# A change to a kernel

A Trainium2 kernel in raw Bass. Each change is traced through the code before it is run; then its result is given, and at the end why.

## The inputs

From the reference program:

~~~python
D_MODEL = 1024
BATCH = 1
SEQ = 2048
DEPTH = 1
CTX_LEN = 256
GRID_W = 64
D_MIX = D_MODEL
HEAD_DIM = 64
D_POOL = D_MIX // 4
D_RWKV = (D_MIX - D_POOL) // 2
D_HGRN = D_MIX - D_POOL - D_RWKV
POOL_WINDOWS = (2, 4, 8, 16)
N_POOL_GROUPS = len(POOL_WINDOWS)
POOL_GROUP = D_POOL // N_POOL_GROUPS
H_RWKV = D_RWKV // HEAD_DIM
H_HGRN = D_HGRN // HEAD_DIM
LORA_W = 64
LORA_A = 64
N_DIR = 2
HGRN_CHUNK = 32
D_RWKV_IN = 3 * D_RWKV + N_DIR * (LORA_W + LORA_A)
D_IN = D_POOL + D_RWKV_IN + 2 * D_HGRN + N_DIR * D_HGRN + D_MIX
ALPHA = float((2 * DEPTH) ** 0.25)
BETA = float((8 * DEPTH) ** -0.25)
LN_EPS = 1e-5
GN_EPS = 64e-5
RMS_EPS = 1e-6
DEPTH_2 = 2
INNER = D_MODEL
A_WIDTH = INNER // 2
B_WIDTH = INNER - A_WIDTH
B_HEADS = B_WIDTH // HEAD_DIM
B_KV_HEADS = B_HEADS // 4
KV_WIDTH = B_KV_HEADS * HEAD_DIM
CONV_WIDTH = 31
Q_BLOCK = 128
ROPE_THETA = 10000.0
C_WIDTH = INNER // 2
C_GROUPS = 4
C_GROUP_DIM = C_WIDTH // C_GROUPS
D_WIDTH = INNER - C_WIDTH
NA_ROWS = 8
def setup_inputs(seed=0):
    out = dict(first_inputs(seed))
    for name, value in second_inputs(seed + 1).items():
        if name != "x":
            out[name + "_2"] = value
    return out
def setup_inputs(seed=0):
    import zlib
    import numpy as np
    out = dict(_drawn_inputs(seed))
    spreads = {}
    factors = {'ctx': 3.826,
     'c_ctx': 3.764,
     'mod_b': 3.835,
     'pool_scale': 4.452,
     'rwkv_w_up': 3.406,
     'rwkv_a0': 8.0,
     'rwkv_gn_g': 7.727,
     'rwkv_gn_b': 8.0,
     'hgrn_norm_g': 7.279,
     'ln_b': 2.872,
     'ctx_2': 4.484,
     'ab_b_ada_2': 8.0,
     'ab_norm_g_2': 8.0,
     'ab_conv_b_2': 8.0,
     'ab_ln_g_2': 8.0,
     'ab_ln_b_2': 8.0,
     'ab_q_norm_g_2': 8.0,
     'ab_k_norm_g_2': 8.0,
     'cd_b_ada_2': 8.0,
     'cd_norm_g_2': 6.981,
     'cd_rpb_2': 8.0}
    for name, (base, spread) in spreads.items():
        noise = np.random.default_rng([zlib.crc32(name.encode()), seed]).standard_normal(out[name].shape)
        drawn = base * np.exp(spread * noise) if base else spread * noise
        out[name] = jnp.asarray(drawn.astype(out[name].dtype))
    for name, factor in factors.items():
        out[name] = (out[name] * factor).astype(out[name].dtype)
    return out
~~~

## The kernel

This version passes the check below. Parts that the changes do not touch are left out, as marked.

~~~python
from contextlib import ExitStack
import numpy as np
import concourse.bass as bass
from concourse import mybir
from concourse.alu_op_type import AluOpType as ALU
F32 = mybir.dt.float32
F32R = mybir.dt.float32r
ACT = mybir.ActivationFunctionType
AX = mybir.AxisListType.X
ds = bass.ds
P = 128
D = 1024
KT = D // P
SEQ = 2048
CTX = 256
T = SEQ + CTX
NT = 512
HD = 64
# ... lines 19 to 26 left out
    def sb(self, name, shape, dt=F32):
        return self.ctx.enter_context(self.nc.sbuf_tensor(f"{self.name}_{name}", list(shape), dt))
    def banks(self, n):
        return [self.ctx.enter_context(self.nc.psum_tensor(f"{self.name}_bank{i}", [P, NT], F32)) for i in range(n)]
    def sem(self, name):
        self.all_sems.append(self.nc.alloc_semaphore(f"{self.name}_{name}"))
        return self.all_sems[-1]
    def sems(self, name, n):
        return [self.sem(f"{name}{i}") for i in range(n)]
class Chain:
    def __init__(self, eng, sem):
        self.eng, self.sem, self.done, self.base, self.n = eng, sem, 0, 0, 0
    def body(self, i, per):
        self.per, self.base, self.n = per, self.done + i * per, 0
    def end(self, count):
        assert self.n == self.per, (self.n, self.per)
        self.done += count * self.per
        self.base, self.n = self.done, 0
    def __call__(self, ins):
        ins.then_inc(self.sem, 1)
        self.n += 1
        self.eng.wait_ge(self.sem, self.base + self.n)
# ... lines 49 to 116 left out
def project_rwkv(nc, s, hT, wv, out, chunks_lat, first_part, row0, shift, w0, w_up, a0, a_up, k_k, k_a, r_k, head_ones, seg, R, E, bonusT, saved):
    W = 2 * P
    NI = MT_R * CH // 2
    ITEMS = [divmod(i, CH // 2) for i in range(NI)]
    TILES = [row0 + 9, row0 + 10] + [row0 + x for m in range(MT_R) for x in (m, 3 + m, 6 + m)]
# ... lines 122 to 124 left out
    LEAD = 6
    CHUNKS = chunks_lat + [(SEQ, CTX)]
    NO = 3
# ... lines 128 to 150 left out
    sg, cum, t2 = ([s.sb(f"{x}{d}", [P, W]) for d in range(2)] for x in ("sg", "cum", "t2"))
# ... lines 152 to 156 left out
    eps_col, sgm = s.sb("eps", [P, 1]), s.sb("sgm", [P, W])
    side = [s.ctx.enter_context(nc.psum_tensor(f"{s.name}_side{x}", [P, NT], F32)) for x in range(3)]
    const_in, eps_set, prm_ready = s.sem("const_in"), s.sem("eps_set"), s.sem("prm_ready")
    raw_in, lora_in, padded, step, fronted = (s.sem(x) for x in ("raw_in", "lora_in", "padded", "step", "fronted"))
    kk_ready, sq_ready, xw_ready, tw_ready, saved_out = (s.sem(x) for x in ("kk_ready", "sq_ready", "xw_ready", "tw_ready", "saved_out"))
    side_full, root, gates, cum_ready, exps = (s.sem(x) for x in ("side_full", "root", "gates", "cum_ready", "exps"))
    arrays_ready, stored, bon_ready, bon_full, bon_sum, bon_out = (
        s.sem(x) for x in ("arrays_ready", "stored", "bon_ready", "bon_full", "bon_sum", "bon_out"))
    def halves(x):
        return x[:].rearrange("p (c t) -> p c t", t=P)
# ... lines 167 to 461 left out
def norm_project(nc, name, x_lat, x_ctx, mod, gain, w, out, groups, ident, eps, later=(), conv=None, rwkv=None):
    NLAT, NCTX = SEQ // P, CTX // P
    TILES = [(x_lat, n, 0, n * P) for n in range(NLAT)] + [(x_ctx, n, 1, SEQ + n * P) for n in range(NCTX)]
    N = len(TILES)
    MC = 384
    PIECES = [(l, c * MC) for l in range(len(later)) for c in range(3 * D // MC)][:12]
    NX = 2 if later else 3
    CHUNKS = [(c * NT, NT) for c in range(SEQ // NT)] + [(SEQ, CTX)]
    with ExitStack() as ctx:
# ... lines 471 to 481 left out
        if later:
# ... lines 483 to 486 left out
            NO = 1
        else:
            weights = weight_tiles()
            w_sb, w_part, w_full, w_high, w_split = weights
            NO = 3
# ... lines 492 to 504 left out
            idn = s1.sb("idn", [P, P])
# ... lines 506 to 518 left out
                w_sb, eo = [hf[0]], [s1.sb("eo", [P, NT])]
# ... lines 520 to 533 left out
            const_in, fac_ready, chain = s1.sem("const_in"), s1.sem("fac_ready"), s1.sem("chain")
# ... lines 535 to 823 left out
        if conv:
            conv_w, conv_b, conv_out = conv
            K, R, HALF = conv_w.shape[0], conv_w.shape[0] // 2, SEQ // 2
# ... lines 827 to 842 left out
        with nc.Block() as block:
# ... lines 844 to 965 left out
            def _(act):
                def store_chunk(k):
                    n, c = divmod(k, 5)
                    t0, cnt = CHUNKS[c]
# ... lines 970 to 1001 left out
def out_project(nc, name, yT, zT, w, parts, kind, gain, bias):
# ... lines 1003 to 1005 left out
    with ExitStack() as ctx:
# ... lines 1007 to 1035 left out
        with nc.Block() as block:
# ... lines 1037 to 1086 left out
            def _(pe):
                def products(u, k):
                    for h in range(2):
                        mm = split_product(nc, ps[2 * u + h][:], [a[:, k, :] for a in m_part[u]],
                                           [a[:, k, h * NT:(h + 1) * NT] for a in w_part], k == 0, k == KT - 1)
                    return mm
# ... lines 1093 to 1118 left out
            def _(dve):
                link = Chain(dve, chain)
# ... lines 1121 to 1172 left out
class Pooling:
    ROWS, W = SEQ // HD, HD
# ... lines 1175 to 1177 left out
        self.nc, self.PT, self.w, self.scale, self.inv_count, self.yT = nc, PT, w, scale, inv_count, yT
# ... lines 1179 to 1183 left out
        self.zeroed, self.const_in, self.u_in = s.sem("zeroed"), s.sem("const_in"), s.sems("u_in", 2)
# ... lines 1185 to 1202 left out
    def vector(self, dve):
        link = Chain(dve, self.chain)
# ... lines 1205 to 1242 left out
D_R = 384
MT_R = D_R // P
CH = T // P
# ... lines 1246 to 1251 left out
def rwkv_scan(nc, R, E, masks, levels, eye, ident, YR):
    C = HD
    NG = MT_R
    NU = 2 * NG
    NCX, NLT = CTX // P, SEQ // P
    NS = NCX + NLT
    LV = 6
# ... lines 1259 to 1261 left out
    CHUNKS = [slice(c * C, (c + 1) * C) for c in range(2)]
    LANES = [(cp, h) for h in range(2) for cp in range(2)]
    PHASES = [(w, b) for b in range(1, LV) for w in "zn"] + [("x", 0), ("p", 0), ("f", 0), ("s", 0)]
    AHEAD = {1: 0, 3: 1, 5: 2, 7: 3, 9: 4, 10: 5}
    PRODS, EVACS = 15, 14
    with ExitStack() as ctx:
# ... lines 1268 to 1271 left out
        W = [[s.sb(f"W{b}{g}", [P, 2, 2, P]) for g in range(NG)] for b in range(2)]
# ... lines 1273 to 1277 left out
        mk = s.sb("mk", [P, 2, 5, C])
        lv = s.sb("lv", [P, 2, LV, P])
        ey = s.sb("ey", [P, P])
        idn = s.sb("idn", [P, P])
# ... lines 1282 to 1286 left out
        const_in, zeroed = s.sem("const_in"), s.sem("zeroed")
# ... lines 1288 to 1303 left out
        with nc.Block() as block:
# ... lines 1305 to 1479 left out
            def _(act):
                act.wait_ge(const_in, 16 * 5)
                def front(k, b, u):
                    act.wait_ge(tl_full, k * (2 * NU) + (b * NU + u + 1))
                    nc.scalar.copy(TK[b][u // 2][:, K_AL:K_V + 1, u % 2, :], tb[:]).then_inc(tl_done, 1)
                def phase(k, b, emit, w, lev, g):
                    made = k * (2 * PRODS) + b * PRODS
                    if w == "z":
                        act.wait_ge(prod[g], made + 2 * lev - 1)
                        n = 2 if lev == 1 else 1
                        nc.scalar.copy(TK[b][g][:, K_Z:K_Z + n, :, :].rearrange("p a u t -> p (a u t)"), db[g][:, 0:n * 2 * P]).then_inc(evac[g], 1)
# ... lines 1491 to 1493 left out
                    elif w == "p":
                        act.wait_ge(prod[g], made + 13)
                        nc.scalar.copy(GY[g][:].rearrange("p c u a k -> p c (u a k)"), gram[:, :, 0:2 * P]).then_inc(gy_done[g], 1)
# ... lines 1497 to 1500 left out
            def _(dve):
# ... lines 1502 to 1504 left out
                def front(k, b, u):
# ... lines 1506 to 1509 left out
                    nc.vector.tensor_tensor(dst, src, mk[:, u % 2, :, :].unsqueeze(1).broadcast_to([P, 2, 5, C]), ALU.mult).then_inc(m4_done, 1)
                def phase(k, b, emit, w, lev, g):
                    made = k * (2 * PRODS) + b * PRODS
                    d = db[g]
                    if w == "n":
                        dve.wait_ge(prod[g], made + 2 * lev)
                        lo = 0 if lev < LV - 1 else 1
                        wt = W[b][g][:, :, lo:, :]
                        nc.vector.tensor_tensor(wt, wt, d[:].rearrange("p (u a t) -> p u a t", u=2, a=2)[:, :, lo:, :], ALU.subtract).then_inc(evac[g], 1)
# ... lines 1519 to 1534 left out
                        if n and emit:
                            dve.wait_ge(y_out[g], k * 64 + (b - 1) * 32)
                            st = nc.vector.tensor_tensor(Y[g][:], d[:, 0:2 * P].rearrange("p (u c t) -> p u c t", u=2, c=2),
                                                         GY[g][:, :, :, 1, :].rearrange("p c u t -> p u c t"), ALU.add)
                        st.then_inc(evac[g], 1)
# ... lines 1540 to 1546 stand in the diff
    HU = HALF // P
    PHASES = [(m, d) for m in range(MT_R) for d in range(2)]
    NP = len(PHASES)
    WALK = [sorted(range(CH), key=lambda c: step_of(d, c)) for d in range(2)]
    NU = NP * CH
    ORDER = ((0, 1), (1, 0))
# ... lines 1553 to 1568 stand in the diff
        S = [s.sb(f"S{u}", [P, HD]) for u in range(6)]
        Y = [s.sb(f"Y{u}", [P, HALF]) for u in range(2)]
        sc = [ctx.enter_context(nc.psum_tensor(f"hg_sc{u}", [P, 2, NT], F32)) for u in range(2)]
# ... lines 1572 to 1581 stand in the diff
        y_kept, y_added, y_out = s.sem("y_kept"), s.sem("y_added"), s.sems("y_out", 2)
        def runs(d):
# ... lines 1584 to 1590 stand in the diff
            return p, n, m, d, WALK[d][n]
        def latents(g):
            p, n = divmod(g, CH)
            return p * NLT + max(0, n - NCX) if g > 0 else 0
        def side(a, j):
            x = (a + j) % 2
            return slice(x * HD, (x + 1) * HD)
        def spot(a, j):
            x = a * PAIRS + j // 2
            return slice(x * HD, (x + 1) * HD)
        with nc.Block() as block:
            @block.sync
# ... lines 1603 to 1613 stand in the diff
                    sp.dma_start(q[m % 2][:], PT[m * P + q0:m * P + q0 + P, 0:SEQ]).then_inc(qv_in[m % 2], 16)
                    sp.dma_start(v[m % 2][:], PT[m * P + i0:m * P + i0 + P, :]).then_inc(qv_in[m % 2], 16)
                load_z(0)
                load_qv(0)
                sp.dma_start(mk[:], masks).then_inc(const_in, 16)
                sp.dma_start(idn[:], ident).then_inc(const_in, 16)
                sp.dma_start(ones[:], head_ones).then_inc(const_in, 16)
                load_z(1)
                for p, (m, d) in enumerate(PHASES):
# ... lines 1623 to 1625 left out
                        load_qv(m + 1)
                    for w, t0 in enumerate(runs(d) if d else ()):
                        sp.wait_ge(y_added, m * NLT + (w + 1) * HU)
                        sp.dma_start(YH[m * P:(m + 1) * P, t0:t0 + HALF], Y[t0 // HALF][:]).then_inc(y_out[t0 // HALF], 16)
                for w in range(2):
# ... lines 1631 to 1663 stand in the diff
                    pool.wait_ge(k_ready, p + 1)
# ... lines 1665 to 1712 stand in the diff
                        act.wait_ge(y_prod, latents(g - NK + 1))
                    act.wait_ge(t_prod, g + 1)
                    nc.scalar.copy(KI[g % NK][:].rearrange("p a t -> p (a t)"), tb[g % 2][:, 0:3 * P]).then_inc(t_evac, 1)
                def keep(g):
                    p, n, m, d, c = unit(g)
                    w = c // HU
                    act.wait_ge(y_prod, latents(g + 1))
                    if c % HU == 0:
# ... lines 1721 to 1802 stand in the diff
                    dve.wait_ge(sc_prod, g + 1)
# ... lines 1804 to 1810 stand in the diff
                        x = nc.vector.scalar_tensor_tensor(new[:], S[(2 * g + i) % 6][:], ec[p % 2][:, at:at + 1], kv, ALU.mult, ALU.add)
                    x.then_inc(states, 1)
                def mask(g):
                    p, n, m, d, c = unit(g)
                    if g >= 2:
                        dve.wait_ge(y_prod, latents(g - 1))
                    pattern = mk[:, d:d + 1, :].broadcast_to([P, 2, MC])
                    nc.vector.tensor_tensor(PR[g % 2][:], sc[g % 2][:, :, 0:MC], pattern, ALU.mult).then_inc(pr_ready, 1)
                def add(g):
                    p, n, m, d, c = unit(g)
                    t = c * P % HALF
                    out = Y[c // HU][:, t:t + P].rearrange("p (a t) -> p a t", a=2)
                    if n == NCX:
                        dve.wait_ge(same_added, 2 * (m + 1))
                    dve.wait_ge(y_prod, latents(g + 1))
                    nc.vector.tensor_tensor(out, yb[:, :, 0:HD], out, ALU.add).then_inc(y_added, 1)
                def times_v(p, i):
                    m = PHASES[p][0]
                    t = slice(i * NT, (i + 1) * NT)
                    dve.wait_ge(same_prod, 4 * m + i + 1)
                    nc.vector.tensor_tensor(k[p % 2][:, t], yb[:, i % 2, :], v[m % 2][:, t], ALU.mult).then_inc(same_evac, 1)
                def add_same(p, w):
                    m = PHASES[p][0]
# ... lines 1834 to 1884 stand in the diff
                        chunk, ra = slice(c * P + a * HD, c * P + (a + 1) * HD), slice(a * HD, (a + 1) * HD)
                        nc.tensor.matmul(tb[g % 2][ra, 0:P], ke[p % 2][:, chunk], idn[:], start=True, stop=True)
                    for a in range(2):
                        chunk = slice(c * P + a * HD, c * P + (a + 1) * HD)
                        for x in range(2):
                            last = nc.tensor.matmul(tb[g % 2][x * HD:(x + 1) * HD, (1 + a) * P:(2 + a) * P], v[m % 2][:, chunk], idn[:], start=True, stop=True)
                    last.then_inc(t_prod, 1)
                def front(g):
# ... lines 1893 to 1896 left out
                        pe.wait_ge(pr_ready, latents(g - 1))
                    for a in range(2):
                        for h in range(2):
                            ra, rh = slice(a * HD, (a + 1) * HD), slice(h * HD, (h + 1) * HD)
                            last = nc.tensor.matmul(sc[g % 2][rh, a, MC:MC + HD], KI[g % NK][ra, 0, rh], KI[g % NK][ra, 1 + a, rh], start=True, stop=True)
# ... lines 1902 to 1908 stand in the diff
                                    rh = slice(h * HD, (h + 1) * HD)
                                    t = (c * P + a * HD) % HALF
                                    tl = slice(t, t + HD)
                                    last = nc.tensor.matmul(sc[g % 2][side(a, j), h, spot(a, j)], LVL[w][rh, j, tl], LVL[w][rh, j, tl], start=True, stop=True)
                    last.then_inc(sc_prod, 1)
# ... lines 1914 to 1920 stand in the diff
                        pe.wait_ge(same_evac, 4 * (m + 1))
                    elif m:
                        pe.wait_ge(y_added, m * NLT)
                    for i, a in enumerate(ORDER[d]):
# ... lines 1925 to 1928 left out
                def back(g):
# ... lines 1930 to 1937 left out
                    last.then_inc(y_prod, 1)
                def same(p, i):
                    m = PHASES[p][0]
                    if i < 2:
                        pe.wait_ge(same_ready, m + 1)
                        pe.wait_ge(y_kept, (m + 1) * NLT)
# ... lines 1944 to 1965 left out
def head_norm(nc, name, items, mean_ones, gather, spread, rope=None, before=None, later=None):
    with ExitStack() as ctx:
        s = Scope(nc, ctx, name)
        WMAX = max(it["w"] for it in items)
        NI, SLOTS, W, NG = len(items), 3, SEQ // 8, 8
# ... lines 1971 to 1973 left out
        for it in items:
            if not any(it["gain"] is x for x in gains):
                gains.append(it["gain"])
        which = [next(j for j, x in enumerate(gains) if x is it["gain"]) for it in items]
# ... lines 1978 to 1989 left out
        MC = 384
# ... lines 1991 to 1998 left out
        const_in, set_up, folded = s.sem("const_in"), s.sem("set_up"), s.sem("folded")
# ... lines 2000 to 2002 left out
        spreaded, scaled, normed, turned, rotated, partial = (s.sem(n) for n in ("spread", "scaled", "normed", "turned", "rotated", "partial"))
# ... lines 2004 to 2006 left out
        def count(n, key):
# ... lines 2008 to 2010 left out
        with nc.Block() as block:
# ... lines 2012 to 2064 left out
            def _(dve):
                def add(n):
                    it, u = items[n], n % SLOTS
                    if it["b"] is not None:
                        dve.wait_ge(a_in[u], 16 * loads(n))
                        nc.vector.tensor_tensor(a[u][:, 0:it["w"]], a[u][:, 0:it["w"]], b[u][:, 0:it["w"]], ALU.add).then_inc(sums, 1)
# ... lines 2071 to 2079 left out
                def scale(n):
# ... lines 2081 to 2200 left out
class Conformer:
    CHUNKS = [(c * NT, NT) for c in range(4)] + [(SEQ, CTX)]
# ... lines 2203 to 2218 left out
        for c, (t0, n) in enumerate(self.CHUNKS):
# ... lines 2220 to 2297 left out
    def gate(self, act, c):
# ... lines 2299 to 2304 left out
        t0 = self.CHUNKS[c][0]
# ... lines 2306 to 2334 left out
def attention(nc, QK, VT, ident, tops, yT, row0):
    NK = T // P
    SC = HD ** -0.5
    BLOCKS = [(kv, pair, c * NT, NT, range(NK)) for kv in range(2) for pair in range(2) for c in range(SEQ // NT)]
# ... lines 2339 to 2342 left out
    TILES = [sum(len(x[4]) for x in BLOCKS[:b]) for b in range(NB + 1)]
    TOPS = []
    for b, (_, _, q0, nq, _) in enumerate(BLOCKS):
# ... lines 2346 to 2366 left out
        for n, part in enumerate(parts if b + 1 < NB else ()):
# ... lines 2368 to 2372 left out
    with ExitStack() as ctx:
        s = Scope(nc, ctx, "at")
        idn, one = s.sb("idn", [P, P]), s.sb("one", [P, HD])
# ... lines 2376 to 2395 left out
        const_in, filled, k_in, v_in = s.sem("const_in"), s.sem("filled"), s.sems("k_in", 2), s.sem("v_in")
# ... lines 2397 to 2409 left out
        with nc.Block() as block:
            @block.sync
            def _(sp):
                def load_q(b):
                    kv, pair, q0, n, _ = BLOCKS[b]
# ... lines 2415 to 2434 left out
                def store(b):
                    kv, pair, q0, n, _ = BLOCKS[b]
# ... lines 2437 to 2460 left out
            def _(pe):
                def scores(t):
# ... lines 2463 to 2465 left out
                    keys = slice(kt * P, (kt + 1) * P)
# ... lines 2467 to 2605 left out
            def _(pool):
# ... lines 2607 to 2614 left out
                def add(t):
                    b = next(b for b in range(NB) if TILES[b] <= t < TILES[b + 1])
                    n, j = width(b), t - TILES[b]
                    pool.wait_ge(exp_done, t + 1)
                    if j == 0:
                        return
                    added[0] = t + 1
                    if j == 1:
                        if b >= 2:
                            pool.wait_ge(z_full, b - 1)
                        if lows[0]:
                            pool.wait_ge(q_low, lows[0])
                        a = nc.gpsimd.tensor_tensor(acc[b % 2][:, 1, 0:n], pr[(t - 1) % 4][:, 1, 0:n], pr[t % 4][:, 1, 0:n], ALU.add)
                        a.then_inc(sum_b, 2)
                    else:
                        pool.wait_ge(sum_b, t)
                        if lows[0]:
                            pool.wait_ge(q_low, lows[0])
                        nc.gpsimd.tensor_tensor(acc[b % 2][:, 1, 0:n], acc[b % 2][:, 1, 0:n], pr[t % 4][:, 1, 0:n], ALU.add).then_inc(sum_b, 1)
                def scale(b):
# ... lines 2635 to 2687 left out
                def add(t):
                    b = next(b for b in range(NB) if TILES[b] <= t < TILES[b + 1])
                    n, j = width(b), t - TILES[b]
                    if j == 0:
                        return
                    dve.wait_ge(exp_done, t + 1)
                    if j == 1:
                        if b >= 2:
                            dve.wait_ge(z_full, b - 1)
                        nc.vector.tensor_tensor(acc[b % 2][:, 0, 0:n], pr[(t - 1) % 4][:, 0, 0:n], pr[t % 4][:, 0, 0:n], ALU.add).then_inc(sum_a, 2)
                    else:
                        dve.wait_ge(sum_a, t)
                        nc.vector.tensor_tensor(acc[b % 2][:, 0, 0:n], acc[b % 2][:, 0, 0:n], pr[t % 4][:, 0, 0:n], ALU.add).then_inc(sum_a, 1)
# ... lines 2701 to 2738 left out
def fourier(nc, PT, w, dft_c, dft_l, yT):
# ... lines 2740 to 2745 left out
    with ExitStack() as ctx:
# ... lines 2747 to 2755 left out
        const_in, cw_prod, cw_ready = (s.sem(n) for n in ("const_in", "cw_prod", "cw_ready"))
        fin, dl_in = s.sems("fin", 4), s.sems("dl_in", 2)
        ab_prod, ab_out, chain, folded = (s.sem(n) for n in ("ab_prod", "ab_out", "chain", "folded"))
        y_prod, y_out, stored = s.sem("y_prod"), s.sem("y_out"), s.sem("stored")
        with nc.Block() as block:
            @block.sync
            def _(sp):
                fv = PT[0:G * P, 0:SEQ].rearrange("(g p) t -> p g t", p=P)
                def load_unit(u):
                    gh, j = UNITS[u]
                    for q in range(NQ):
                        t0 = (2 * q + j) * P
# ... lines 2768 to 2833 left out
            def _(dve):
                link = Chain(dve, chain)
# ... lines 2836 to 2881 left out
def neighbours(nc, QKV, rpb, one_hot, ident, yT, row0):
    NH, QT, ROW = 8, SEQ // P, 64
    R, NDC, NDD = 8, 31, 16
# ... lines 2885 to 2887 left out
    def window(j):
        lo = min(max(2 * j - 4, 0), SEQ // ROW - R)
        inner = 2 <= j < QT - 2
        return lo, R + inner, lo - 2 * j + R - 1, inner
    with ExitStack() as ctx:
# ... lines 2893 to 2895 left out
        idn = s.sb("idn", [P, P])
        rp = s.sb("rp", [64, NH, NDD])
        raw = s.sb("raw", [P, 64])
        const_in, filled, rp_ready, prod, taken = (s.sem(n) for n in ("const_in", "filled", "rp_ready", "prod", "taken"))
# ... lines 2900 to 2926 left out
        def slots(j):
            lo, rows, _, _ = window(j)
# ... lines 2929 to 2933 left out
        with nc.Block() as block:
# ... lines 2935 to 2954 left out
            def _(pe):
                def scores(n):
                    p, j = STEPS[n]
                    lo, rows, _, _ = window(j)
# ... lines 2959 to 3039 left out
            def _(dve):
                def add(n):
                    p, j = STEPS[n]
                    lo, rows, d0, inner = window(j)
                    dve.wait_ge(s_full, n + 1)
                    if n >= 2:
                        dve.wait_ge(exp_ready, 2 * n - 2)
                    table = bi[:, 2 * p:2 * p + 2, :, :] if inner else bt[:, 2 * p:2 * p + 2, d0:d0 + R, :]
                    table = table.rearrange("p h d w -> p h (d w)")
                    nc.vector.tensor_tensor(sw[n % 2][:, :, 0:NT], win[:, 0, :, :], table[:, :, 0:NT], ALU.add).then_inc(added, 1)
# ... lines 3050 to 3075 left out
                def scale(n):
# ... lines 3077 to 3121 left out
            def _(act):
# ... lines 3123 to 3137 left out
                def take(n, h):
# ... lines 3139 to 3142 left out
                    nc.scalar.copy(pt[n % 2][:, h, 4:4 + w, :].rearrange("p a b -> p (a b)"), tb[:, 0:w * P]).then_inc(tb_out, 1)
                def keep_values(p, t):
# ... lines 3145 to 3148 left out
                    nc.scalar.copy(v[p % 2][:, g[0]:g[-1] + 1, :].rearrange("p a b -> p (a b)"), ta[:, 0:len(g) * P]).then_inc(v_ready, 1)
# ... lines 3150 to 3176 left out
def program(nc, a, out):
# ... lines 3178 to 3180 left out
    pT1, pT2, pT3 = scratch("pT1", (33 * P, T)), scratch("pT2", (22 * P, T)), scratch("pT3", (24 * P, T))
    y1, y2, y3 = (scratch(f"y{i}", (D, T)) for i in range(3))
    R, E = scratch("rwkv_chunks", (CH, MT_R, 2, P, 5, P)), scratch("rwkv_ends", (P, 6, 2 * CH))
    bonus, YR, YH = scratch("bonus", (D_R, SEQ)), scratch("y_rwkv", (2, D_R, SEQ)), scratch("y_hgrn", (D_R, SEQ))
    x1, x2, c2, qk = scratch("x1", (SEQ, D)), scratch("x2", (SEQ, D)), scratch("c2", (CTX, D)), scratch("qk", (5 * P, T))
    modulation(nc, [(a["c"], a["c_ctx"], a["mod_w"][0], a["mod_b"][0], mods[0])])
    later = [(a["c_2"], a["c_ctx_2"], a["ab_w_ada_2"][0], a["ab_b_ada_2"][0], mods[1]),
             (a["c_2"], a["c_ctx_2"], a["cd_w_ada_2"][0], a["cd_b_ada_2"][0], mods[2])]
    rwkv = (2, *[a[n][0] for n in ("rwkv_shift", "rwkv_w0", "rwkv_w_up", "rwkv_a0", "rwkv_a_up", "rwkv_k_k", "rwkv_k_a", "rwkv_r_k")],
# ... lines 3190 to 3196 stand in the diff
        items.append(dict(w=SEQ, a=YR[0, r, :], b=YR[1, r, :], center=1, eps=64e-5, gain=a["rwkv_gn_g"][0, r],
                          bias=a["rwkv_gn_b"][0, r], plus=bonus[r, :], rotate=0, out=y1[(2 + m) * P:(3 + m) * P, 0:SEQ]))
        items.append(dict(w=SEQ, a=YH[r, :], b=None, center=0, eps=1e-6, gain=a["hgrn_norm_g"][0, r],
                          bias=None, plus=None, rotate=0, out=y1[(5 + m) * P:(6 + m) * P, 0:SEQ]))
    head_norm(nc, "hn", items, a["head_mean"], a["head_gather"], a["head_spread"], None,
# ... lines 3202 to 3215 left out
    gates = mods[1]
# ... lines 3217 to 3304 left out
~~~

## The check

Each version is built for the chip and then run in the instruction-level simulator with its race detector on. The run must end, and the outputs must be finite and agree with the reference within bounds. A version can fail by a data race, a semaphore race, a deadlock, NaN or inf, wrong values, a read of memory that it has not written, or a refusal by the build. The simulator fills memory that was never written with NaN and refuses most reads of bytes that still belong to an earlier tile.

## Change 1, to the kernel above

~~~diff
--- before.py
+++ after.py
@@ -1540,7 +1540,7 @@
                 for u in range(NU):
                     front(0, 0, u)
                 scan(lambda k, b, emit: walk(k, b, emit, phase, front))
-def hgrn(nc, PT, q0, i0, z0, seg, masks, ident, head_ones, YH):
+def hgrn(nc, PT, q0, i0, z0, masks, ident, head_ones, YH):
     LV = 6
     HALF = SEQ // 2
     NLT, NCX = SEQ // P, CTX // P
@@ -1553,16 +1553,18 @@
     LEAD, NK = 3, 5
     PAIRS = LV // 2
     MC = 2 * PAIRS * HD
-    SPAN = T // 2
+    REGIONS = (slice(0, HALF), slice(HALF, SEQ), slice(SEQ, T))
+    BLOCKS = [T >> (j + 1) for j in range(LV - 1)]
+    STARTS = [sum(BLOCKS[:j]) for j in range(LV)]
     with ExitStack() as ctx:
         s = Scope(nc, ctx, "hg")
         q, v = [s.sb(f"q{u}", [P, SEQ]) for u in range(2)], [s.sb(f"v{u}", [P, T]) for u in range(2)]
-        z, cum, cumk = s.sb("z", [P, T]), s.sb("cum", [P, T]), s.sb("cumk", [P, T])
+        f, fb = [s.sb(f"f{u}", [P, T]) for u in range(2)], [s.sb(f"fb{u}", [P, STARTS[-1]]) for u in range(2)]
         k, ke = [s.sb(f"k{u}", [P, T]) for u in range(2)], [s.sb(f"ke{u}", [P, T]) for u in range(2)]
         qe = [s.sb(f"qe{u}", [P, SEQ]) for u in range(2)]
         ec = [s.sb(f"ec{u}", [P, 2 * CH]) for u in range(2)]
         LVL = [s.sb(f"lv{u}", [P, LV, HALF]) for u in range(2)]
-        sgm, mk, idn = s.sb("sgm", [P, T]), s.sb("mk", [P, 2, MC]), s.sb("idn", [P, P])
+        mk, idn = s.sb("mk", [P, 2, MC]), s.sb("idn", [P, P])
         ones = s.sb("ones", [P, P])
         KI = [s.sb(f"KI{u}", [P, 3, P]) for u in range(NK)]
         PR = [s.sb(f"P{u}", [P, 2, MC]) for u in range(2)]
@@ -1571,11 +1573,9 @@
         sc = [ctx.enter_context(nc.psum_tensor(f"hg_sc{u}", [P, 2, NT], F32)) for u in range(2)]
         yb = ctx.enter_context(nc.psum_tensor("hg_yb", [P, 2, NT], F32))
         tb = [ctx.enter_context(nc.psum_tensor(f"hg_tb{u}", [P, NT], F32)) for u in range(2)]
-        const_in, z_in, qv_in = s.sem("const_in"), s.sem("z_in"), s.sems("qv_in", 2)
-        achain, ln_ready, lf_ready, lfk_ready, cum_ready, cumk_ready = (
-            s.sem(n) for n in ("achain", "ln_ready", "lf_ready", "lfk_ready", "cum_ready", "cumk_ready"))
-        k_ready, qexp, ke_arg, ke_ready, qe_ready = (s.sem(n) for n in ("k_ready", "qexp", "ke_arg", "ke_ready", "qe_ready"))
-        lv_arg, lv_exp, lv_ready = s.sems("lv_arg", 2), s.sems("lv_exp", 2), s.sems("lv_ready", 2)
+        const_in, z_in, qv_in = s.sem("const_in"), s.sems("z_in", 2), s.sems("qv_in", 2)
+        k_ready, ke_raw, f_ready, block_step = (s.sem(n) for n in ("k_ready", "ke_raw", "f_ready", "block_step"))
+        q_step, k_step, q_level, k_level = s.sems("q_step", 2), s.sems("k_step", 3), s.sems("q_level", 2), s.sems("k_level", 2)
         t_prod, t_evac, sc_prod, states, pr_ready, y_prod = (
             s.sem(n) for n in ("t_prod", "t_evac", "sc_prod", "states", "pr_ready", "y_prod"))
         k_summed, same_ready, same_prod, same_evac, same_added = (s.sem(n) for n in ("k_summed", "same_ready", "same_prod", "same_evac", "same_added"))
@@ -1584,7 +1584,18 @@
             return (0, HALF) if d == 0 else (HALF, 0)
         def halves(ap, b, d):
             x = ap.rearrange("p (n h b) -> p n h b", h=2, b=b)
-            return (x[:, :, 1, :], x[:, :, 0, :], x[:, :, 0, b - 1:b]) if d == 0 else (x[:, :, 0, :], x[:, :, 1, :], x[:, :, 1, 0:1])
+            return (x[:, :, 1, :], x[:, :, 0, :]) if d == 0 else (x[:, :, 0, :], x[:, :, 1, :])
+        def region(d, w):
+            return REGIONS[w] if w == 2 else slice(runs(d)[w], runs(d)[w] + HALF)
+        def products(p, j):
+            if j == 0:
+                return f[p % 2][:]
+            return ec[p % 2][:] if j == LV else fb[p % 2][:, STARTS[j - 1]:STARTS[j]]
+        def factors(p, j, r):
+            x = products(p, j)[:, r.start >> j:r.stop >> j]
+            late, early = halves(x, 1, PHASES[p][1])
+            n = (r.stop - r.start) >> (j + 1)
+            return late.broadcast_to([P, n, 2 ** j]), early.broadcast_to([P, n, 2 ** j])
         def unit(g):
             p, n = divmod(g, CH)
             m, d = PHASES[p]
@@ -1603,11 +1614,12 @@
             def _(sp):
                 def load_z(p):
                     m, d = PHASES[p]
-                    if p:
-                        sp.wait_ge(lfk_ready, p)
-                        sp.wait_ge(cum_ready, 2 * p)
-                    sp.dma_start(z[:], PT[m * P + z0 + d * D_R:m * P + z0 + d * D_R + P, :]).then_inc(z_in, 16)
-                    sp.dma_start(sgm[:], seg[:, d, :]).then_inc(z_in, 16)
+                    if p >= 2:
+                        for w in range(3):
+                            sp.wait_ge(k_step[w], LV * (p - 1))
+                        for w in range(2):
+                            sp.wait_ge(q_step[w], (LV + 1) * (p - 1))
+                    sp.dma_start(f[p % 2][:], PT[m * P + z0 + d * D_R:m * P + z0 + d * D_R + P, :]).then_inc(z_in[p % 2], 16)
                 def load_qv(m):
                     if m >= 2:
                         sp.wait_ge(y_added, NLT * (m - 1))
@@ -1631,33 +1643,18 @@
                     sp.wait_ge(y_out[w], 16 * MT_R)
             @block.gpsimd
             def _(pool):
-                def level_args(p, u):
-                    d, t0 = PHASES[p][1], runs(PHASES[p][1])[u]
-                    pool.wait_ge(cumk_ready, 2 * p + 2)
-                    if p:
-                        pool.wait_ge(sc_prod, (p - 1) * CH + NCX + HU * (u + 1))
-                    for j in range(LV):
-                        later, _, r = halves(cum[:, t0:t0 + HALF], 2 ** j, d)
-                        _, earlier, _ = halves(cumk[:, t0:t0 + HALF], 2 ** j, d)
-                        lo, eo, _ = halves(LVL[u][:, j, :], 2 ** j, d)
-                        rb = r.broadcast_to([P, HALF >> (j + 1), 2 ** j])
-                        nc.gpsimd.tensor_tensor(lo, later, rb, ALU.subtract)
-                        nc.gpsimd.tensor_tensor(eo, rb, earlier, ALU.subtract).then_inc(lv_arg[u], 1)
-                def ke_args(p):
-                    d = PHASES[p][1]
-                    at = HD - 1 if d == 0 else 0
-                    pool.wait_ge(cumk_ready, 2 * p + 2)
-                    cv, ckv = (x[:].rearrange("p (c t) -> p c t", t=HD) for x in (cum, cumk))
-                    nc.gpsimd.tensor_tensor(ke[p % 2][:].rearrange("p (c t) -> p c t", t=HD), cv[:, :, at:at + 1].broadcast_to([P, 2 * CH, HD]),
-                                            ckv, ALU.subtract).then_inc(ke_arg, 1)
-                def less_z(p):
-                    pool.wait_ge(lf_ready, p + 1)
-                    nc.gpsimd.tensor_tensor(k[p % 2][:], ke[p % 2][:], z[:], ALU.subtract).then_inc(lfk_ready, 1)
-                def times_q(p):
-                    m = PHASES[p][0]
-                    pool.wait_ge(qv_in[m % 2], (m // 2 + 1) * 32)
-                    pool.wait_ge(qexp, p + 1)
-                    nc.gpsimd.tensor_tensor(qe[p % 2][:], qe[p % 2][:], q[m % 2][:], ALU.mult).then_inc(qe_ready, 1)
+                def key_step(p, w, j):
+                    r = region(PHASES[p][1], w)
+                    if j == 0:
+                        pool.wait_ge(ke_raw, p + 1)
+                        pool.wait_ge(f_ready, p + 1)
+                    else:
+                        pool.wait_ge(k_step[w], LV * p + j)
+                        pool.wait_ge(block_step, LV * p + j)
+                    if w < 2:
+                        pool.wait_ge(k_level[w], LV * p + j + 1)
+                    _, early = halves(ke[p % 2][:, r], 2 ** j, PHASES[p][1])
+                    nc.gpsimd.tensor_tensor(early, early, factors(p, j, r)[0], ALU.mult).then_inc(k_step[w], 1)
                 def same(p):
                     m = PHASES[p][0]
                     x = k[p % 2][:, 0:SEQ]
@@ -1665,48 +1662,52 @@
                     nc.gpsimd.tensor_tensor(x, x, k[1 - p % 2][:, 0:SEQ], ALU.add).then_inc(k_summed, 1)
                     pool.wait_ge(k_summed, m + 1)
                     nc.gpsimd.tensor_tensor(x, x, q[m % 2][:], ALU.mult).then_inc(same_ready, 1)
-                less_z(0)
-                ke_args(0)
-                times_q(0)
+                for j in range(LV):
+                    key_step(0, 2, j)
+                for j in range(LV):
+                    key_step(0, 0, j)
                 for p in range(NP):
-                    level_args(p, 1)
+                    for j in range(LV):
+                        key_step(p, 1, j)
                     if p + 1 < NP:
-                        less_z(p + 1)
-                        ke_args(p + 1)
-                        level_args(p + 1, 0)
-                        times_q(p + 1)
+                        for j in range(LV):
+                            key_step(p + 1, 2, j)
                         if PHASES[p + 1][1]:
                             same(p + 1)
+                        for j in range(LV):
+                            key_step(p + 1, 0, j)
             @block.scalar
             def _(act):
-                link = Chain(act, achain)
-                def magnitude(p):
-                    act.wait_ge(z_in, (p + 1) * 32)
+                def raw_keys(p):
+                    act.wait_ge(z_in[p % 2], (p // 2 + 1) * 16)
+                    if p >= 2:
+                        act.wait_ge(t_prod, (p - 1) * CH)
+                    nc.scalar.activation(ke[p % 2][:], f[p % 2][:], ACT.Sigmoid, scale=-1.0).then_inc(ke_raw, 1)
+                def keep_keys(p):
                     if p >= 2 and PHASES[p][1]:
                         act.wait_ge(same_added, 2 * PHASES[p][0])
                     elif p >= 2:
                         act.wait_ge(same_ready, PHASES[p][0])
-                    link(nc.scalar.activation(k[p % 2][:], z[:], ACT.Abs))
-                def soft(p):
-                    link(nc.scalar.activation(k[p % 2][:], k[p % 2][:], ACT.Exp, scale=-1.0))
-                def softplus(p):
-                    nc.scalar.activation(k[p % 2][:], k[p % 2][:], ACT.Ln, bias=1.0).then_inc(ln_ready, 1)
-                def exp_k(p):
-                    act.wait_ge(cumk_ready, 2 * p + 2)
-                    nc.scalar.activation(k[p % 2][:], k[p % 2][:], ACT.Exp).then_inc(k_ready, 1)
-                def exp_cum(p):
-                    act.wait_ge(cum_ready, 2 * p + 2)
-                    if p >= 2:
-                        act.wait_ge(y_prod, (p - 1) * NLT)
-                    nc.scalar.activation(qe[p % 2][:], cum[:, 0:SEQ], ACT.Exp)
-                    at = HD - 1 if PHASES[p][1] == 0 else 0
-                    nc.scalar.activation(ec[p % 2][:], cum[:].rearrange("p (c t) -> p c t", t=HD)[:, :, at], ACT.Exp).then_inc(qexp, 1)
-                def exp_ke(p):
-                    act.wait_ge(ke_arg, p + 1)
-                    nc.scalar.activation(ke[p % 2][:], ke[p % 2][:], ACT.Exp).then_inc(ke_ready, 1)
-                def exp_levels(p, u, j, count=1):
-                    act.wait_ge(lv_arg[u], LV * p + j + count)
-                    nc.scalar.activation(LVL[u][:, j:j + count, :], LVL[u][:, j:j + count, :], ACT.Exp).then_inc(lv_exp[u], count)
+                    nc.scalar.activation(k[p % 2][:, 0:SEQ], f[p % 2][:, 0:SEQ], ACT.Sigmoid, scale=-1.0).then_inc(k_ready, 1)
+                def gates(p):
+                    act.wait_ge(ke_raw, p + 1)
+                    act.wait_ge(k_ready, p + 1)
+                    nc.scalar.activation(f[p % 2][:], f[p % 2][:], ACT.Sigmoid).then_inc(f_ready, 1)
+                def level(p, w, j):
+                    d = PHASES[p][1]
+                    r = region(d, w)
+                    late, early = halves(LVL[w][:, j, :], 2 ** j, d)
+                    asks, _ = halves(qe[p % 2][:, r], 2 ** j, d)
+                    _, keys = halves(ke[p % 2][:, r], 2 ** j, d)
+                    if p and j == 0:
+                        act.wait_ge(sc_prod, (p - 1) * CH + NCX + HU * (w + 1))
+                    if j:
+                        act.wait_ge(k_step[w], LV * p + j)
+                    else:
+                        act.wait_ge(ke_raw, p + 1)
+                    nc.scalar.copy(early, keys).then_inc(k_level[w], 1)
+                    act.wait_ge(q_step[w], (LV + 1) * p + j + 1)
+                    nc.scalar.copy(late, asks).then_inc(q_level[w], 1)
                 def turned(g):
                     if g >= NK:
                         act.wait_ge(sc_prod, g - NK + 1)
@@ -1721,82 +1722,61 @@
                         act.wait_ge(y_out[w], 16 * m)
                     t = c * P % HALF
                     nc.scalar.copy(Y[w][:, t:t + P].rearrange("p (a t) -> p a t", a=2), yb[:, :, 0:HD]).then_inc(y_kept, 1)
-                magnitude(0)
-                soft(0)
-                softplus(0)
-                exp_cum(0)
-                exp_k(0)
-                exp_ke(0)
-                for g in range(LEAD):
+                raw_keys(0)
+                keep_keys(0)
+                gates(0)
+                for j in range(LV):
+                    level(0, 0, j)
+                    if j in (2, 3):
+                        turned(j - 2)
+                for g in range(2, LEAD):
                     turned(g)
-                exp_levels(0, 0, 0, 3)
-                exp_levels(0, 0, 3, 3)
                 for g in range(NU):
                     p, n = divmod(g, CH)
                     if g + LEAD < NU:
                         turned(g + LEAD)
                     if unit(g)[4] < NLT and unit(g)[3] == 0:
                         keep(g)
-                    if n in (3, 4):
-                        exp_levels(p, 1, 2 * (n - 3))
-                        exp_levels(p, 1, 2 * (n - 3) + 1)
-                    if n in (5, 6):
-                        exp_levels(p, 1, n - 1)
+                    if n < LV:
+                        level(p, 1, n)
                     if p + 1 < NP:
-                        if n == 0:
-                            magnitude(p + 1)
                         if n == 1:
-                            soft(p + 1)
-                        if n == 2:
-                            softplus(p + 1)
-                        if n == 8:
-                            exp_cum(p + 1)
-                        if n == 10:
-                            exp_k(p + 1)
-                        if n == 11:
-                            exp_ke(p + 1)
-                        if n >= 12:
-                            exp_levels(p + 1, 0, n - 12)
+                            raw_keys(p + 1)
+                        if n == 3:
+                            keep_keys(p + 1)
+                        if n == 4:
+                            gates(p + 1)
+                        if 9 <= n < 9 + LV:
+                            level(p + 1, 0, n - 9)
             @block.vector
             def _(dve):
-                def log_f(p):
-                    dve.wait_ge(ln_ready, p + 1)
+                def blocks(p, j):
+                    if j == 1:
+                        dve.wait_ge(f_ready, p + 1)
+                        if p >= 2:
+                            for w in range(3):
+                                dve.wait_ge(k_step[w], LV * (p - 1))
+                    else:
+                        dve.wait_ge(block_step, LV * p + j - 1)
+                    late, early = halves(products(p, j - 1), 1, 0)
+                    out = products(p, j).rearrange("p (n h) -> p n h", h=1)
+                    nc.vector.tensor_tensor(out, late, early, ALU.mult).then_inc(block_step, 1)
+                def first_asks(p, w):
+                    m, d = PHASES[p]
+                    r = region(d, w)
+                    dve.wait_ge(f_ready, p + 1)
+                    dve.wait_ge(qv_in[m % 2], (m // 2 + 1) * 32)
                     if p >= 2:
-                        dve.wait_ge(t_prod, (p - 1) * CH)
-                    nc.vector.scalar_tensor_tensor(ke[p % 2][:], z[:], 0.0, k[p % 2][:], ALU.min, ALU.subtract).then_inc(lf_ready, 1)
-                def running_sums(p, part):
-                    d = PHASES[p][1]
-                    lo = part * SPAN
-                    to = slice(lo + SPAN - 1, lo - 1 if lo else None, -1) if d else slice(lo, lo + SPAN)
-                    dve.wait_ge(lf_ready, p + 1)
-                    if p:
-                        for u in range(2):
-                            dve.wait_ge(lv_arg[u], LV * p)
-                        dve.wait_ge(ke_arg, p)
-                        dve.wait_ge(qexp, p)
-                    nc.vector.tensor_tensor_scan(cum[:, to], sgm[:, to], ke[p % 2][:, to], 0.0, ALU.mult, ALU.add).then_inc(cum_ready, 1)
-                def less_k(p, part):
-                    to = slice(part * SPAN, (part + 1) * SPAN)
-                    dve.wait_ge(cum_ready, 2 * p + part + 1)
-                    dve.wait_ge(lfk_ready, p + 1)
-                    nc.vector.tensor_tensor(cumk[:, to], cum[:, to], k[p % 2][:, to], ALU.subtract).then_inc(cumk_ready, 1)
-                def first_level_args():
-                    d, t0 = PHASES[0][1], runs(PHASES[0][1])[0]
-                    dve.wait_ge(cumk_ready, 2)
-                    for j in range(LV):
-                        later, _, r = halves(cum[:, t0:t0 + HALF], 2 ** j, d)
-                        _, earlier, _ = halves(cumk[:, t0:t0 + HALF], 2 ** j, d)
-                        lo, eo, _ = halves(LVL[0][:, j, :], 2 ** j, d)
-                        rb = r.broadcast_to([P, HALF >> (j + 1), 2 ** j])
-                        nc.vector.tensor_tensor(lo, later, rb, ALU.subtract)
-                        nc.vector.tensor_tensor(eo, rb, earlier, ALU.subtract).then_inc(lv_arg[0], 1)
-                def level_q(p, u, j):
-                    m, d = PHASES[p]
-                    t0 = runs(d)[u]
-                    dve.wait_ge(lv_exp[u], LV * p + j + 1)
-                    lo, _, _ = halves(LVL[u][:, j, :], 2 ** j, d)
-                    lq, _, _ = halves(q[m % 2][:, t0:t0 + HALF], 2 ** j, d)
-                    nc.vector.tensor_tensor(lo, lo, lq, ALU.mult).then_inc(lv_ready[u], 1)
+                        dve.wait_ge(y_prod, (p - 1) * NLT)
+                    nc.vector.tensor_tensor(qe[p % 2][:, r], q[m % 2][:, r], f[p % 2][:, r], ALU.mult).then_inc(q_step[w], 1)
+                def ask_step(p, w, j):
+                    r = region(PHASES[p][1], w)
+                    dve.wait_ge(q_step[w], (LV + 1) * p + j + 1)
+                    dve.wait_ge(q_level[w], LV * p + j + 1)
+                    if j:
+                        dve.wait_ge(block_step, LV * p + j)
+                    late, _ = halves(qe[p % 2][:, r], 2 ** j, PHASES[p][1])
+                    nc.vector.tensor_tensor(late, late, factors(p, j, r)[1], ALU.mult).then_inc(q_step[w], 1)
                 def state(g, i):
                     p, n, m, d, c = unit(g)
                     at = 2 * c + ORDER[d][i]
@@ -1804,7 +1784,7 @@
                     kv = sc[g % 2][:, ORDER[d][i], MC:MC + HD]
                     new = S[(2 * g + i + 1) % 6]
                     if n == 0 and i == 0:
-                        dve.wait_ge(qexp, p + 1)
+                        dve.wait_ge(block_step, LV * (p + 1))
                         x = nc.vector.tensor_copy(new[:], kv)
                     else:
                         dve.wait_ge(states, 2 * g + i)
@@ -1834,51 +1814,51 @@
                     dve.wait_ge(same_evac, 4 * m + 2 * w + 2)
                     dve.wait_ge(y_kept, NLT * (m + 1))
                     nc.vector.tensor_tensor(Y[w][:], Y[w][:], k[p % 2][:, w * HALF:(w + 1) * HALF], ALU.add).then_inc(same_added, 1)
-                log_f(0)
-                for part in range(2):
-                    running_sums(0, part)
-                for part in range(2):
-                    less_k(0, part)
-                first_level_args()
+                first_asks(0, 0)
+                for j in range(1, LV + 1):
+                    blocks(0, j)
+                first_asks(0, 1)
+                for j in range(LV):
+                    ask_step(0, 0, j)
                 dve.wait_ge(const_in, 48)
                 state(0, 0)
                 state(0, 1)
-                for j in range(LV):
-                    level_q(0, 0, j)
                 for g in range(NU):
                     p, n = divmod(g, CH)
-                    if n in (4, 5, 8):
-                        for j in range(2):
-                            level_q(p, 1, 2 * (4, 5, 8).index(n) + j)
-                    if p and n == 0:
-                        level_q(p, 0, LV - 1)
-                    if p + 1 < NP:
-                        if n == 3:
-                            log_f(p + 1)
-                        if n in (6, 7):
-                            running_sums(p + 1, n - 6)
-                        if n in (8, 9):
-                            less_k(p + 1, n - 8)
-                        if n >= 13:
-                            level_q(p + 1, 0, n - 13)
                     if g + 1 < NU:
                         state(g + 1, 0)
                         if unit(g + 1)[4] < NLT:
                             mask(g + 1)
                         state(g + 1, 1)
+                    if unit(g)[4] < NLT and unit(g)[3]:
+                        add(g)
                     if unit(g)[3] and n < NCX:
                         times_v(p, 2 * n)
                         times_v(p, 2 * n + 1)
                         add_same(p, n)
-                    if unit(g)[4] < NLT and unit(g)[3]:
-                        add(g)
+                    if n < LV:
+                        ask_step(p, 1, n)
+                    if p + 1 < NP:
+                        if n == 6:
+                            for j in range(1, 3):
+                                blocks(p + 1, j)
+                        if n == 7:
+                            for j in range(3, LV + 1):
+                                blocks(p + 1, j)
+                            first_asks(p + 1, 0)
+                        if n == 8:
+                            first_asks(p + 1, 1)
+                        if 9 <= n < 9 + LV:
+                            ask_step(p + 1, 0, n - 9)
             @block.tensor
             def _(pe):
                 def turn(g):
                     p, n, m, d, c = unit(g)
                     if n == 0:
-                        pe.wait_ge(ke_ready, p + 1)
+                        pe.wait_ge(k_step[2], LV * (p + 1))
                         pe.wait_ge(qv_in[m % 2], (m // 2 + 1) * 32)
+                    if n >= NCX and (n - NCX) % HU == 0:
+                        pe.wait_ge(k_step[(n - NCX) // HU], LV * (p + 1))
                     if g >= 2:
                         pe.wait_ge(t_evac, g - 1)
                     for a in range(2):
@@ -1902,7 +1882,8 @@
                     if c < NLT:
                         w = (n - NCX) // HU
                         if (n - NCX) % HU == 0:
-                            pe.wait_ge(lv_ready[w], LV * (p + 1))
+                            pe.wait_ge(q_level[w], LV * (p + 1))
+                            pe.wait_ge(k_level[w], LV * (p + 1))
                         for j in range(LV):
                             for h in range(2):
                                 for a in range(2):
@@ -1914,7 +1895,8 @@
                 def asked(g):
                     p, n, m, d, c = unit(g)
                     pe.wait_ge(states, 2 * g + 1)
-                    pe.wait_ge(qe_ready, p + 1)
+                    if (n - NCX) % HU == 0:
+                        pe.wait_ge(q_step[(n - NCX) // HU], (LV + 1) * (p + 1))
                     if n > NCX:
                         pe.wait_ge(y_added if d else y_kept, m * NLT + n - NCX)
                     elif d:
@@ -3190,7 +3172,7 @@
             a["head_ones"], a["seg_64"], R, E, bonus, scratch("lora_saved", (2 * P, T)))
     norm_project(nc, "p1", a["x"][0], a["ctx"][0], mods[0], None, a["w_in"][0], pT1, (), a["ident"], 1e-5, later, rwkv=rwkv)
     rwkv_scan(nc, R, E, a["rwkv_masks"], a["rwkv_levels"], a["eye_64"], a["ident"], YR)
-    hgrn(nc, pT1, 13 * P, 16 * P, 19 * P, a["seg_64"], a["hgrn_masks"], a["ident"], a["head_ones"], YH)
+    hgrn(nc, pT1, 13 * P, 16 * P, 19 * P, a["hgrn_masks"], a["ident"], a["head_ones"], YH)
     items = []
     for m in range(MT_R):
         r = slice(m * P, (m + 1) * P)
~~~

### Trace

1. Hunks in order.
 - Signature and call lose `seg`.
 - Constants: `SPAN` goes; `REGIONS`, `BLOCKS`, `STARTS` come.
 - Buffers: `z`, `cum`, `cumk`, `sgm` go; `f` ×2 and `fb` ×2 come.
 - Semaphores: `z_in` becomes a pair; `k_step` ×3, `q_step`, `q_level`, `k_level` ×2, `ke_raw`, `f_ready`, `block_step` come.
 - Helpers `halves`, `region`, `products`, `factors`.
 - sync: `load_z`. gpsimd: `key_step`. scalar: `raw_keys`, `keep_keys`, `gates`, `level`. vector: `blocks`, `first_asks`, `ask_step`, and `add` moved before `times_v`. tensor: waits in `turn`, `front`, `asked`.

2. Space. T = 2304, so `BLOCKS` = 1152, 576, 288, 144, 72 and `STARTS` = 0, 1152, 1728, 2016, 2160, 2232. Removed: 4 × 9216 = 36864 bytes. Added: 2 × 9216 + 2 × 8928 = 36288. The footprint shrinks.

3. Shapes. `products(p, 6)` is `ec`, 2·CH = 36 columns. `blocks(p, 6)` takes 72 columns, `halves(..., 1, 0)` gives [P,36,1], and out is [P,36,1]. `factors` for REGIONS[2], j=5: slice 2048>>5 = 64 to 72, eight columns, halves of 4, broadcast [P,4,32]; `early` of ke is [P,4,32]. Equal. At j=0 the width is [P,128,1] against [P,128,1]. For w=0 at d=1, `region` is 1024:2048, which divides by 64. `late`, already three-dimensional, broadcasts its last axis of size 1. The views are consistent.

4. Arithmetic. For d=0, the key at a position needs the product of the later gates in its chunk. `key_step` j multiplies the early half by the late block's full product; after six levels this gives the product over later positions. Queries start as q·f and the late half gains the early block's product, so they include their own gate. `level` copies keys after j steps and asks after j steps; late × early at level j gives the decay between the two. For d=1 `halves` swaps the names, and `blocks` with d fixed at 0 is commutative. `ec` is the chunk product, so `state` is served. The mathematics holds, and no exp of a difference remains.

5. Question: can `f` be overwritten early? `load_z(2)` waits `k_step[w] >= 6` and `q_step[w] >= 7`. The level-0 products, `blocks(0,1)` also reads f[0]. Its completion is implied: `key_step` j=1 waits `block_step >= 1`, and k_step 6 follows. `gates` is implied through `f_ready`. `keep_keys` reads f before gates, by `k_ready`. Sigmoid(-z) runs first, and `gates` waits on both `ke_raw` and `k_ready`. Closed. The `z_in` count: parity p%2, (p//2+1)·16, one DMA per phase, each parity reloaded only after consumption. Closed.

6. `raw_keys(p)` for p>=2 writes ke[p%2]; readers are `turn`, covered by `t_prod >= (p-1)·18`, pool's in-place `key_step`, covered through the `k_step` counts that `turn` waited on, and `level` copies of phase p-2, on the same scalar queue. Those copies precede; completion is implied by `k_level[w]` 6(p-1), which `key_step` for w<2 waited on before k_step reached its final value, which `turn` waited on. Closed. For p=1 ke[1] is new.

7. `keep_keys` writes k[p%2][:, 0:SEQ]. Question: p odd (d=1) overwrites which readers? For p=3, `same_added >= 2` means 2·PHASES[3][0] = 2: both `add_same` of m=0, which read k[1]. For p=2, `same_ready >= 1`: `same(1)` read k[0]. Closed. The pool now reads only 0:SEQ of k, which matches. The unprinted line of `same` is 1664, where the hunk shows `pool.wait_ge(k_ready, p + 1)`.

8. `key_step(p, w, 0)` reads ke and f, writing ke early. It waits `k_level[w] >= 6p+1`, that is, the copy has read. For w=2 there is no copy. j=1: `k_step[w] >= 6p+1` and `k_level >= 6p+2`. In `level(p,w,1)` the copy waits `k_step >= 6p+1`. For j=1 it copies `early` at block 2, which j=0 wrote. Then pool j=1 waits for that copy. Closed. Each semaphore has one incrementing engine: k_step pool, k_level and q_level scalar, q_step vector, block_step vector.

9. Writers of `fb`, p>=2: `blocks` j=1 waits `k_step[w] >= 6(p-1)` for all three, covering pool readers of fb of phase p-2. Vector's own `ask_step` readers of fb finished: p-2's `ask_step` precede on the queue, and their completion is carried by `q_step` waits, as `asked` of p-2 waited `q_step` 7(p-1), and `y_prod` of that phase was waited by vector. For `ec[p%2]`: readers are `state` of phase p-2, same queue, long complete through `states`.

10. `first_asks` writes qe[p%2] after `y_prod >= (p-1)·16`, which covers all `back` of phase p-2. Scalar `level` copies from qe: `ask_step` waits `q_level >= 6p+j+1`, so the j=5 copy is done before `ask_step` 5. Closed. At p = 0, the `f_ready` and `qv_in` waits suffice.

11. LVL reuse. `level(p, w, 0)` waits `sc_prod >= (p-1)·18 + 2 + 8(w+1)`. For p=1, w=0: 10, front(0..9) contains run 0, n=2..9. w=1: 18. Closed. Later j follow in order on scalar. PE waits `q_level` and `k_level` ≥ 6(p+1). One gap: `asked` tests `(n - NCX) % HU == 0`, at n=2 and 10: indices 0 and 1. `asked` only runs for latents.

12. Deadlock. Start: scalar raw, keep, gates, then `level(0,0,0)`: copy, wait `q_step[0] >= 1` from `first_asks(0,0)`. Level 1 waits `k_step[0] >= 1`; pool does w=2 first, needing `block_step` up to 5 from vector's `blocks`, which need only f_ready. Vector then `first_asks(0,1)`, `ask_step`. Scalar after level 2 calls `turned(0)`, needing t_prod 1: PE `turn(0)` waits `k_step[2] >= 6`, which pool reaches without scalar. `turned(1)` equally. `turned(2)` is after all levels; `turn(2)` waits `k_step[0] >= 6`, needing k_level[0] = 6. Good.

13. Trips at phase turn. Scalar at g=0..5 does `level(0,1,n)` after `turned(g+3)`, so at n=5 level 5, with `turned(8)`; `turned(10)` at g=7 needs `turn(10)` on k_step[1] = 6. Fine. `level(0,1,n)` waits `q_step[1] >= n+1`; vector `ask_step(0,1,n-1)` is at g=n-1 after `state(g+1)`, which needs sc_prod g+2, hence `t_evac` g+2: `turned(g+1)` already issued. `mask(n+1)` needs `y_prod` of older units, supplied by PE. At n=9..14 `level(p+1,0,·)`; at n=15, `turned(18)` needs k_step[2] of p+1, independent of scalar except raw keys at n=1 and gates at n=4. But pool does `key_step(p,1,·)` first, then w=2, done. `turned(20)` at n=17 follows level 5 at n=14. For p+1 odd, `same(p+1)` sits before w=0 key steps and waits only `k_ready`, an unprinted line and `k_summed`; q is loaded. Scalar's `keep_keys(p+1)` at n=3 for p+1=2 waits `same_ready >= 1`, produced in the prior phase. For p+1=3: `same_added >= 2`, vector at phase 1 n<2, long past. At p=1, scalar's `keep` only runs for d=0.

14. The move of `add` before `times_v`: these fall at n≥2 and n<2 respectively in d=1, so never the same trip. `add` at n=2 waits `same_added`, done at n=0,1. `yb` use by `times_v` against `back` is unchanged. `ask_step` in n<6 of d=1: vector at n=0 waits in `times_v` for `same_prod`, needing PE `same`, needing `same_ready` and `y_kept >= 16(m+1)`. Scalar at g=18 start: its `keep` calls are all issued, the last at n=17. Scalar's `level(1,1,0)` at g=18 waits q_step[1] ≥ 8, from `first_asks(1,1)` at n=8. No circle.

15. `blocks(p+1,1)` at n=6 of phase p waits `k_step[w] >= 6p` for all w at p+1>=2: phase p-1 keys, done. `f_ready >= p+2`: gates at scalar n=4. Gates waits `z_in`: `load_z(p+1)` on sync sits where lines 1623-1625 are left out; it needs only phase p-1 steps, though its queue position behind YH stores cannot be seen. In phase d=1, stores wait `y_added`, all reached by that phase's end; if `load_z(p+2)` precedes them it is early enough, as the printed prologue's two loads suggest.

16. Operand legality. Pool reads only SBUF. Scalar copies SBUF to SBUF. Vector tensor_tensor inputs start at partition 0. `early` in place with equal patterns is fine. `f` feeds fp32 matmul nowhere.

17. Values: with sigmoid factors in (0,1), products may underflow to 0, which is harmless and finite; PSUM use does not change. The Trainium skill puts `sigmoid` in an activation set that is loaded automatically.

18. Weighing. The riskiest new access is pool's in-place write of `ke` beside scalar's copy; `pool.wait_ge(k_level[w], LV * p + j + 1)` closes it. The remaining uncertainty is the unprinted sync lines and `front`. The forecast is a pass.

Verdict before the run: it passes the check (chance of passing: 77 in 100).

### Result

The version passed the check.

## Why change 1 passed

A near version failed with a semaphore race:

~~~text
SemaphoreRace: Activation (I-26184) waits for semaphore $101 hg_z_in >= 16, which can be met by SP (I-25721) (incremented it to 16) and also by SP (I-25727) (incremented it to 32): on hardware the wait may pass after either.
~~~

From that version to this one:

~~~diff
--- before.py
+++ after.py
@@ -1574,5 +1574,5 @@
         yb = ctx.enter_context(nc.psum_tensor("hg_yb", [P, 2, NT], F32))
         tb = [ctx.enter_context(nc.psum_tensor(f"hg_tb{u}", [P, NT], F32)) for u in range(2)]
-        const_in, z_in, qv_in = s.sem("const_in"), s.sem("z_in"), s.sems("qv_in", 2)
+        const_in, z_in, qv_in = s.sem("const_in"), s.sems("z_in", 2), s.sems("qv_in", 2)
         k_ready, ke_raw, f_ready, block_step = (s.sem(n) for n in ("k_ready", "ke_raw", "f_ready", "block_step"))
         q_step, k_step, q_level, k_level = s.sems("q_step", 2), s.sems("k_step", 3), s.sems("q_level", 2), s.sems("k_level", 2)
@@ -1620,5 +1620,5 @@
                         for w in range(2):
                             sp.wait_ge(q_step[w], (LV + 1) * (p - 1))
-                    sp.dma_start(f[p % 2][:], PT[m * P + z0 + d * D_R:m * P + z0 + d * D_R + P, :]).then_inc(z_in, 16)
+                    sp.dma_start(f[p % 2][:], PT[m * P + z0 + d * D_R:m * P + z0 + d * D_R + P, :]).then_inc(z_in[p % 2], 16)
                 def load_qv(m):
                     if m >= 2:
@@ -1680,5 +1680,5 @@
             def _(act):
                 def raw_keys(p):
-                    act.wait_ge(z_in, (p + 1) * 16)
+                    act.wait_ge(z_in[p % 2], (p // 2 + 1) * 16)
                     if p >= 2:
                         act.wait_ge(t_prod, (p - 1) * CH)
~~~

The near version broke at the load of `f`. The change double-buffers it, and the sync queue issues `load_z(0)` and `load_z(1)` in its prologue. Under `if p >= 2:` neither has a wait, so both DMAs are in flight together.

The near version let both increment one `z_in`, while scalar waited `act.wait_ge(z_in, (p + 1) * 16)`. The message shows it: the wait for `hg_z_in >= 16` can be met by SP I-25721 or by I-25727, likely the loads of phases 0 and 1. Sixteen may come from the wrong load, or, by the Trainium skill's DMA page, from a mixture of both loads' per-engine increments, so `raw_keys(0)` could read `f[0]` before it has landed.

Here `z_in` is `s.sems("z_in", 2)`, the load increments `z_in[p % 2]`, and scalar waits `(p // 2 + 1) * 16` on the same index. Phases 0, 2, 4 ask 16, 32, 48 on one semaphore; phases 1, 3, 5 do so on the other. Before `load_z(p)` with p >= 2, the waits on `k_step` and `q_step` stand behind phase p-2's gates, which stand behind its `z_in` wait. So each semaphore has one load in flight.

The rule is the skill's one semaphore per in-flight slot; the checker refuses an increment that the wait did not count but that can meet it in a counted one's place, when it is ordered neither after the wait nor after the increments that the wait counted. The old kernel's single `z` protected its single semaphore: `if p:` waited for `lfk_ready` and `cum_ready` before reloading.

On a chip. No chip run of this version is shown, and a pass in the simulator leaves that open.

The trace in hindsight. The forecast was right. Step 5 decided it: "one DMA per phase, each parity reloaded only after consumption", though it did not say that one shared semaphore would race. Step 18 ranked the in-place `ke` write riskiest; the near run points to `z_in`.

Step 10 holds: its `y_prod` wait covers the tensor queue's reads of `qe` in phase p-2, and vector itself waited on `q_level` in that phase's `ask_step` calls, which covers scalar's copies.

Step 15 rested on left-out sync lines and guessed from the prologue; the pass settles that no deadlock arose in the simulator. Its "Gates waits `z_in`" is inexact: `gates` waits on `ke_raw` and `k_ready`, and the `z_in` wait stands in `raw_keys`. Steps 7 and 13 are false in calling a line of `same` unprinted: line 1664, `pool.wait_ge(k_ready, p + 1)`, stands in the kernel listing, between two hunks, and `same` has no other line left out.

To carry over. When a single buffer with one DMA semaphore becomes two buffers loaded ahead, check that each in-flight load that is waited for by itself has its own semaphore, and that wait index and count follow that slot's own loads.
